# A change to a kernel

A Trainium2 kernel in raw Bass for eight cores. Each change is traced through the code before it is run; then its result is given, and at the end why.

## The inputs

From the reference program:

~~~python
D_MODEL = 1024
BATCH = 8
SEQ = 4096
DEPTH = 2
N_A = DEPTH // 2
N_B = DEPTH - N_A
CONV_WIDTH = 3
N_HEADS = 16
HEAD_DIM = D_MODEL // N_HEADS
D_FF = -(-8 * D_MODEL // (3 * 256)) * 256
Q_BLOCK = 128
N_MOD = 6
LN_EPS = 1e-5
DEEPNORM_ALPHA = (2.0 * DEPTH) ** 0.25
DEEPNORM_BETA = (8.0 * DEPTH) ** -0.25
def setup_inputs(seed: int = 0) -> dict:
    key = jax.random.key(seed)
    ks = jax.random.split(key, 24)
    D, F, H = D_MODEL, D_FF, N_HEADS
    nrm = lambda k, shape, scale: jax.random.normal(k, shape, jnp.float32) * scale
    return {
        "x": nrm(ks[0], (BATCH, SEQ, D), 1.0),
        "c": nrm(ks[1], (BATCH, D), 1.0),
        "w_ada": nrm(ks[2], (DEPTH, D, N_MOD * D), 0.5 * D ** -0.5),
        "b_ada": nrm(ks[3], (DEPTH, N_MOD * D), 0.02),
        "conv_w_in": nrm(ks[4], (N_A, D, 3 * D), D ** -0.5),
        "conv_w": nrm(ks[5], (N_A, CONV_WIDTH, D), CONV_WIDTH ** -0.5),
        "conv_w_out": nrm(ks[6], (N_A, D, D), DEEPNORM_BETA * D ** -0.5),
        "w_ada_kv": nrm(ks[7], (D, 2 * D), 0.5 * D ** -0.5),
        "b_ada_kv": nrm(ks[8], (2 * D,), 0.02),
        "w_k": nrm(ks[9], (D, D), D ** -0.5),
        "w_v": nrm(ks[10], (D, D), DEEPNORM_BETA * D ** -0.5),
        "w_f": nrm(ks[11], (D, H), D ** -0.5),
        "b_f": jax.random.uniform(ks[12], (H,), jnp.float32, 1.0, 5.0),
        "attn_w_q": nrm(ks[13], (N_B, D, D), D ** -0.5),
        "attn_w_o": nrm(ks[14], (N_B, D, D), DEEPNORM_BETA * D ** -0.5),
        "ffn_w_gate": nrm(ks[15], (DEPTH, D, F), D ** -0.5),
        "ffn_w_up": nrm(ks[16], (DEPTH, D, F), D ** -0.5),
        "ffn_w_down": nrm(ks[17], (DEPTH, F, D), DEEPNORM_BETA * F ** -0.5),
        "ln1_g": 1.0 + nrm(ks[18], (DEPTH, D), 0.02),
        "ln1_b": nrm(ks[19], (DEPTH, D), 0.02),
        "ln2_g": 1.0 + nrm(ks[20], (DEPTH, D), 0.02),
        "ln2_b": nrm(ks[21], (DEPTH, D), 0.02),
    }
~~~

## The kernel

This version passes the check below. Parts that the changes do not touch are left out, as marked.

~~~python
import numpy as np
import concourse.bass as bass
import concourse.mybir as mybir
from concourse.bass_utils import run_bass_kernel_spmd
F32 = mybir.dt.float32
BF16 = mybir.dt.bfloat16
AF = mybir.ActivationFunctionType
ALU = mybir.AluOpType
D = 1024
S = 4096
NH = 16
DFF = 2816
NFC = DFF // 128
TT = 512
NT = S // TT
KC = D // 128
# ... lines 17 to 32 left out
def build():
    nc = bass.Bass("TRN2", target_bir_lowering=False)
    pe, act, dve, pool, sp = nc.tensor, nc.scalar, nc.vector, nc.gpsimd, nc.sync
    sem = nc.alloc_semaphore
    A = nc.alloc_sbuf_tensor
    now = [0]
    def din(name, shape, dt=F32):
        return nc.dram_tensor(name, shape, dt, kind="ExternalInput").ap()
    x = din("x", [S, D])
    cT = din("cT", [128, 8])
    w_ada = din("w_ada", [2, D, 6 * D])
    b_all = din("b_all", [128, 112])
    w_ada_kv = din("w_ada_kv", [D, 2 * D])
    conv_w_in = din("conv_w_in", [D, 3 * D])
    convw = din("convw", [128, 24])
    conv_w_out = din("conv_w_out", [D, D])
    w_k = din("w_k", [D, D])
    w_v = din("w_v", [D, D])
    w_f = din("w_f", [D, NH])
    b_f = din("b_f", [NH, 1])
    w_q = din("w_q", [D, D])
    w_o = din("w_o", [D, D])
    w_gate = din("w_gate", [2, D, DFF])
    w_up = din("w_up", [2, D, DFF])
    w_down = din("w_down", [2, DFF, D])
    lnv = din("lnv", [128, 64])
    ident_in = din("ident", [128, 128])
    mask_in = din("trimask", [128, 512])
    out = nc.dram_tensor("out", [S, D], F32, kind="ExternalOutput").ap()
    AXS = [nc.dram_tensor("axs%d" % i, [NT, 128, KC * TT], F32).ap() for i in range(3)]
# ... lines 63 to 69 stand in the diff
    identb = A("identb", [128, 128], BF16)
    onesb = A("onesb", [128, 128], BF16)
    maskb = A("maskb", [128, 128], BF16)
    modT = A("modT", [128, 112], F32)
    bT = A("bT", [128, 112], F32)
    lnvt = A("lnvt", [128, 64], F32)
    cvw = A("cvw", [128, 24], F32)
    cin = A("cin", [128, 8], F32)
    cact = A("cact", [128, 8], F32)
    nbf = A("nbf", [NH, 1], F32)
    epsc = A("epsc", [128, 1], F32)
    onec = A("onec", [128, 1], F32)
    Wf = A("Wf", [128, KC, NH], BF16)
    pv = A("pv", [128, NV * 8], F32)
    carry = A("carry", [128, KC, 2], F32)
    CAR = A("CAR", [NH, 1], F32)
    arena0 = (nc.sbuf_base + 31) // 32 * 32
    def at(name, kb, shape, dt):
        return nc.alloc_sbuf_tensor_at(name, shape, dt, offset=arena0 + int(kb * 1024))
    def mvec(l, v):
        return modT[:, l * 48 + v * 8: l * 48 + v * 8 + 8]
# ... lines 91 to 96 left out
    def flat(t):
        return t[:, :, :].rearrange("p a b -> p (a b)")
# ... lines 99 to 136 left out
        dve.tensor_scalar(out=pvec(i), in0=src, scalar1=s, scalar2=None, op0=ALU.mult).then_inc(pv_s, 1)
        npv[0] += 1
    def pv_one_plus(i, src, s):
        dve.tensor_scalar(out=pvec(i), in0=src, scalar1=1.0, scalar2=s, op0=ALU.add, op1=ALU.mult).then_inc(pv_s, 1)
        npv[0] += 1
    def pv_second_norm(l):
        b = 1 + 5 * l
        pv_one_plus(b + 4, mvec(l, 4), 1.0)
        dve.wait_ge(pv_s, npv[0])
        dve.tensor_tensor(out=pvec(b + 2), in0=lvec(0, l), in1=pvec(b + 4), op=ALU.mult).then_inc(pv_s, 1)
        dve.tensor_tensor(out=pvec(b + 3), in0=lvec(1, l), in1=pvec(b + 4), op=ALU.mult).then_inc(pv_s, 1)
        npv[0] += 2
        dve.wait_ge(pv_s, npv[0])
        dve.tensor_tensor(out=pvec(b + 3), in0=pvec(b + 3), in1=mvec(l, 3), op=ALU.add).then_inc(pv_s, 1)
        npv[0] += 1
    c_a_out = [sem("c_aout%d" % i) for i in range(3)]
    c_h_out = sem("c_hout")
    ada_ev = sem("ada_ev")
    m_in = sem("m_in")
    wf_in = sem("wf_in")
# ... lines 157 to 163 stand in the diff
    def load_first_values(h):
        sp.dma_start(out=VB0[h % 6][:, :, :], in_=VSd[h, :, 0:TT // 128, :]).then_inc(kv0_in[h % 6], 16)
    Wq = at("Wq", 28, [128, KC, D], BF16)
    Wo = at("Wo", 144, [128, KC, D], BF16)
    def stage_conv():
        acc = [at("acc%d" % i, 4 * i, [128, 1024], F32) for i in range(2)]
        stg = [at("mstg%d" % i, 8 + 4 * i, [128, 1024], F32) for i in range(5)]
        Win = at("Win", 28, [128, 2, 3, KC, 512], BF16)
        Wout = at("Wout", 76, [128, KC, D], BF16)
        XT = at("XT", 92, [128, 4, D], F32)
        H = at("H", 108, [128, KC, TT], BF16)
        H2 = at("H2", 116, [128, KC, TT], BF16)
        Z = at("Z", 124, [128, KC, TT], BF16)
        U = [at("U%d" % i, 132 + 2.125 * i, [128, TT + 2], F32) for i in range(2)]
        VSb = [at("VSb%d" % i, 136.25 + 2 * i, [128, TT], F32) for i in range(2)]
        CV = [at("CV%d" % i, 140.25 + 2 * i, [128, TT], F32) for i in range(2)]
        AXs = [at("AX%d" % i, (162, 178, 146)[i], [128, KC, TT], F32) for i in range(3)]
        RB = at("RB", 194, [128, KC, TT], BF16)
        RS = at("RS", 202, [128, TT], F32)
        c_in = sem("c_in")
# ... lines 184 to 189 left out
        xT = sem("xT")
# ... lines 191 to 205 left out
        lno = sem("c_lno")
# ... lines 207 to 237 left out
        def load_x(t):
            if t > 0:
                sp.wait_ge(xT, 8 * t)
            sp.dma_start(out=XT[:, :, :], in_=x[t * TT:(t + 1) * TT, :].rearrange("(s p) d -> p s d", p=128)
                         ).then_inc(x_in, 16)
        def store(t):
            sp.wait_ge(lno, 8 * t + 8)
            sp.dma_start(out=AXS[0][t], in_=flat(AXs[t % 3])).then_inc(c_a_out[t % 3], 16)
            sp.dma_start(out=HS[0][t], in_=flat(H2)).then_inc(c_h_out, 16)
# ... lines 247 to 252 left out
            load_x(1)
            wait_w(sp, ("Win", 2, 0))
            for i in range(16, 28):
                load_ada(i)
            load_x(2)
            for i in range(28, NADA):
                load_ada(i)
            for t in range(2, NT):
                store(t - 2)
                if t + 1 < NT:
                    load_x(t + 1)
        def pool_prog():
            pool.dma_start(out=maskb[:, :], in_=mask_in[:, 0:128]).then_inc(m_in, 16)
            pool.dma_start(out=Wf[:, :, :], in_=w_f.rearrange("(kc p) n -> p kc n", p=128)).then_inc(wf_in, 16)
            pool.wait_ge(ada_acc, 11)
            for i, (n0, n) in enumerate(((0, 256), (256, 256), (512, 512))):
                for part in PARTS:
                    load_w(("Win", i, part), Win[:, n0 // 512, part, :, n0 % 512:n0 % 512 + n],
                           conv_w_in[:, part * D + n0:part * D + n0 + n].rearrange("(kc p) n -> p kc n", p=128))
            load_mat("Wout", Wout, conv_w_out)
# ... lines 273 to 283 stand in the diff
                if n == 9:
                    pool.wait_ge(yc, 8 * NT)
                load_gate_up(0, n)
            pool.wait_ge(c_a_out[1], 16 * 3)
            for n in range(8, 11):
                load_down(0, n)
        def pe_transposes(t, ch):
            if ch == 0:
                pe.wait_ge(x_in, 16 * (t + 1))
            pe_wait_bank(("cx", t, ch))
            for s_ in range(4):
                ins = pe.transpose(rbank(("cx", t, ch))[:, s_ * 128:(s_ + 1) * 128],
                                   XT[:, s_, ch * 128:(ch + 1) * 128], ident[:, :])
            ins.then_inc(xT, 1)
        def pe_ada(v):
            pe.wait_ge(ada_acc, 8 * v + 8)
            if v > 0:
                pe.wait_ge(ada_ev, v)
            if v == 5:
                pe.wait_ge(lnr, 1)
# ... lines 304 to 373 left out
        def act_transposed(t, ch):
# ... lines 375 to 377 left out
            act.wait_ge(xT, 8 * t + ch + 1)
# ... lines 379 to 394 left out
        def act_affine(t, m):
# ... lines 396 to 402 left out
            act.activation(out=ax[:, m, :], in_=ax[:, m, :], func=AF.Identity,
                           scale=aG[:, m:m + 1], bias=aB[:, m:m + 1]).then_inc(lno, 1)
# ... lines 405 to 574 left out
        def sp_next():
            sp.wait_ge(bcv, 24 * NT)
            sp.wait_ge(xT, 8 * NT)
# ... lines 578 to 604 left out
    def load_down(l, n):
        load_w(("dn", l, n), Wd[l][n // 4][:, 2 * n % 8:2 * n % 8 + 2, :],
               w_down[l][n * 256:(n + 1) * 256, :].rearrange("(f p) n -> p f n", p=128))
# ... lines 608 to 612 left out
    def stage_ffn(l, ax_in, h_in, ax_dst, gvec, aG, aB, final, before):
# ... lines 614 to 616 left out
        AX = at(q + "AX", (162, 160)[l], [128, KC, TT], F32)
# ... lines 618 to 629 left out
        a_ld = fsem("a_ld")
# ... lines 631 to 643 left out
        lno = fsem("lno")
        a_out = fsem("aout")
# ... lines 646 to 699 left out
        def pe_front(t):
            h = Hs[t % 2]
            pe.wait_ge(h_ld[t % 2], 16 * ((T0 + t) // 2 + 1))
            for f in range(NFC):
                for k in range(2):
# ... lines 705 to 708 left out
                    if t == 0 and final and f == 2 and k == 0:
                        pe.wait_ge(ot_s, NT * NH)
# ... lines 711 to 735 left out
        def pe_back(t):
# ... lines 737 to 760 left out
            if final:
                for n in range(8):
                    s_, half = n // 2, n % 2
                    if n < 2:
                        pe.wait_ge(lno, 8 * (T0 + t) + 4 + 4 * half)
                    pe_wait_bank(("fo", t, n))
                    for k in range(4):
                        ins = pe.transpose(rbank(("fo", t, n))[:, k * 128:(k + 1) * 128],
                                           AX[:, half * 4 + k, s_ * 128:(s_ + 1) * 128], ident[:, :])
# ... lines 770 to 780 left out
        def act_back(t):
            yield
            yield
            for m in range(KC):
                if t == NT - 1:
                    act.wait_ge(cen, 8 * (T0 + t) + m + 1)
                    act.activation(out=Hs[t % 2][:, m, :], in_=AX[:, m, :], func=AF.Square).then_inc(sq_s, 1)
# ... lines 788 to 798 left out
            for m in range(KC):
                act.wait_ge(nrm, 8 * (T0 + t) + m + 1)
                act.activation(out=AX[:, m, :], in_=AX[:, m, :], func=AF.Identity,
                               scale=aG[:, m:m + 1], bias=aB[:, m:m + 1]).then_inc(lno, 1)
# ... lines 803 to 860 left out
        def dve_down(t):
            a0 = A0[t]
            dve.wait_ge(a_ld, 16 * (T0 + t + 1))
            for m in range(KC):
                dve.wait_ge(yc, 8 * (T0 + t) + m + 1)
                dve.scalar_tensor_tensor(out=AX[:, m, :], in0=rbank(("fd", l, t, m))[:, :], scalar=gvec[:, m:m + 1],
                                         in1=AX[:, m, :], op0=ALU.mult, op1=ALU.add).then_inc(y_used, 1)
                if m > 0:
# ... lines 869 to 871 left out
                    dve.tensor_tensor(out=RS[:, :], in0=AX[:, 0, :] if m == 1 else RS[:, :], in1=AX[:, m, :],
                                      op=ALU.add).then_inc(acc_s, 1)
            dve_two_terms(RS, Hs[t % 2], 0, a0 + 7)
        def dve_back(t):
# ... lines 876 to 879 left out
            for m in range(KC):
                dve.scalar_tensor_tensor(out=AX[:, m, :], in0=banks[6][:, :], scalar=-1.0 / D, in1=AX[:, m, :],
# ... lines 882 to 888 left out
                dve.tensor_tensor(out=RS[:, :] if m == 0 else SQ[:, :], in0=AX[:, m, :], in1=AX[:, m, :],
# ... lines 890 to 899 left out
            for m in range(KC):
                dve.tensor_tensor(out=AX[:, m, :], in0=AX[:, m, :], in1=RS[:, :], op=ALU.mult).then_inc(nrm, 1)
# ... lines 902 to 913 left out
        def load_h(t):
            if t >= 2:
                sp.wait_ge(var_s, T0 + t - 1)
            sp.dma_start(out=flat(Hs[t % 2]), in_=h_in[t]).then_inc(h_ld[t % 2], 16)
        def store(t):
            sp.wait_ge(lno, 8 * (T0 + t) + 8)
            sp.dma_start(out=ax_dst[t], in_=flat(AX)).then_inc(a_out, 16)
# ... lines 921 to 936 left out
        def sp_prog():
# ... lines 938 to 941 left out
            sp.dma_start(out=flat(AX), in_=ax_in[0]).then_inc(a_ld, 16)
# ... lines 943 to 945 left out
            for t in range(1, NT):
                if t + 1 < NT:
                    load_h(t + 1)
                if not final:
                    store(t - 1)
                    sp.wait_ge(a_out, 16 * t)
                else:
                    sp.wait_ge(oT, 8 * t)
                sp.dma_start(out=flat(AX), in_=ax_in[t]).then_inc(a_ld, 16)
# ... lines 955 to 963 left out
            dve_down(t)
        if final:
            for back in (pe_back, act_back, dve_back):
                for _ in back(NT - 1):
                    pass
            return None
        def sp_next():
            sp.wait_ge(up_s, NFC * NT)
            sp.wait_ge(a_out, 16 * 2)
            yield
            sp.wait_ge(yc, KC * NT)
            yield
            store(NT - 1)
            sp.wait_ge(a_out, 16 * NT)
            yield
        return (lambda: pe_back(NT - 1)), (lambda: act_back(NT - 1)), (lambda: dve_back(NT - 1)), sp_next, up_s, yc
    def stage_kv(before):
        Wk = at("Wk", 44, [128, KC, D], BF16)
        Wv = at("Wv", 60, [128, KC, D], BF16)
        AXs = [at("AXk%d" % i, (0, 92)[i], [128, KC, TT], F32) for i in range(2)]
# ... lines 984 to 990 stand in the diff
        ONE16 = at("ONE16", 192, [NH, TT], F32)
        FB4 = at("FB4", 24, [NH, 4, TT], BF16)
        up_done, down_done = before[4], before[5]
        a_ld = [sem("k_ald%d" % i) for i in range(2)]
        hk_act = sem("hk_act")
        hk_dve = sem("hk_dve")
        hq_act = sem("hq_act")
        hq_dve = sem("hq_dve")
        hq_out = [sem("hq_out%d" % i) for i in range(2)]
        f_s = sem("k_f")
        lf_s = sem("k_lf")
        nf_s = sem("k_nf")
        fb_s = sem("k_fb")
        fb_out = sem("k_fbout")
        k_s = sem("k_k")
        kev_act = sem("k_kev_act")
        kev_dve = sem("k_kev_dve")
        k_out = [sem("k_kout%d" % i) for i in range(2)]
# ... lines 1009 to 1015 stand in the diff
        qA, qB = pvec(13), mvec(1, 0)
        KS4 = KSd[:, 0:64, :].rearrange("(pr a) d t -> a d pr t", a=2)
        VS4 = VSd.rearrange("h p j c -> p h j c")
        for c in range(NT):
            take(("kf", c))
            for pr in range(KC):
                take(("kk", c, pr))
            for n in range(8):
                take(("kv", c, n))
        def free_k(c, pr):
            n = 8 * c + pr
            pe.wait_ge((kev_act, kev_dve)[n % 2], n // 2 + 1)
        def free_v(c, n):
            n = 8 * c + n
            pe.wait_ge((vev_act, vev_dve)[n % 2], n // 2 + 1)
        freed["kf"] = lambda c: pe.wait_ge(lf_s, 2 * c + 1)
        freed["kk"] = free_k
        freed["kv"] = free_v
        def pe_tile(c):
            HKV = HKVs[c % 2]
# ... lines 1036 to 1040 left out
            for kc in range(KC):
                ins = pe.matmul(rbank(("kf", c))[0:NH, :], Wf[:, kc, :], HKV[:, kc, :], start=(kc == 0), stop=(kc == KC - 1))
# ... lines 1043 to 1065 left out
        def act_hkv(c):
            AX, HKV = AXs[c % 2], HKVs[c % 2]
            act.wait_ge(a_ld[c % 2], 16 * (c // 2 + 1))
            if c >= 2:
                act.wait_ge(v_s, 8 * (c - 1))
            for ch in range(0, KC, 1 if c == 0 else 2):
                act.activation(out=HKV[:, ch, :], in_=AX[:, ch, :], func=AF.Identity,
# ... lines 1073 to 1078 left out
                               scale=qA[:, ch:ch + 1], bias=qB[:, ch:ch + 1]).then_inc(hq_act, 1)
        def act_tile(c):
            act.wait_ge(f_s, c + 1)
            if c > 0:
                act.wait_ge(nf_s, c)
            act.activation(out=LF[:, :], in_=rbank(("kf", c))[0:NH, :], func=AF.Exp, scale=-1.0,
                           bias=nbf[:, 0:1]).then_inc(lf_s, 1)
            act.wait_ge(lf_s, 2 * c + 1)
            act.activation(out=LF[:, :], in_=LF[:, :], func=AF.Ln, bias=1.0).then_inc(lf_s, 1)
            act_hq(c)
            yield
            if c >= 2:
                act.wait_ge(k_out[c % 2], 32 * (c // 2))
            for pr in range(0, KC, 2):
                act.wait_ge(k_s, 8 * c + pr + 1)
                act.activation(out=KTs[c % 2][:, pr, :], in_=rbank(("kk", c, pr))[:, :],
                               func=AF.Copy).then_inc(kev_act, 1)
                yield
                yield
            if c + 1 < NT:
                act_hkv(c + 1)
# ... lines 1100 to 1110 stand in the diff
                yield
        def dve_hkv(c):
            AX, HKV = AXs[c % 2], HKVs[c % 2]
            dve.wait_ge(a_ld[c % 2], 16 * (c // 2 + 1))
            if c >= 2:
                dve.wait_ge(v_s, 8 * (c - 1))
            for ch in range(1, KC, 2):
                dve.tensor_scalar(out=HKV[:, ch, :], in0=AX[:, ch, :], scalar1=kvA[:, ch:ch + 1],
                                  scalar2=kvB[:, ch:ch + 1], op0=ALU.mult, op1=ALU.add).then_inc(hk_dve, 1)
        def dve_hq(c):
            dve.wait_ge(a_ld[c % 2], 16 * (c // 2 + 1))
            if c == 0:
                dve.wait_ge(f_s, 1)
            if c >= 2:
                dve.wait_ge(hq_out[c % 2], 16 * (c // 2))
            for ch in range(1, KC, 2):
                dve.tensor_scalar(out=HQs[c % 2][:, ch, :], in0=AXs[c % 2][:, ch, :], scalar1=qA[:, ch:ch + 1],
                                  scalar2=qB[:, ch:ch + 1], op0=ALU.mult, op1=ALU.add).then_inc(hq_dve, 1)
        def dve_gate(c):
            dve.wait_ge(lf_s, 2 * c + 2)
# ... lines 1131 to 1147 left out
            dve.tensor_copy(out=FB4[:, 3, :], in_=NR[:, :]).then_inc(fb_s, 1)
        def dve_tile(c):
            if c == 0:
                dve.memset(ONE16[:, :], 1.0).then_inc(init_s, 1)
                dve.memset(CAR[:, :], 0.0).then_inc(init_s, 1)
                dve.memset(FB4[:, 0, :], -1.0).then_inc(init_s, 1)
            dve_hq(c)
            yield
            dve_gate(c)
            if c >= 2:
                dve.wait_ge(k_out[c % 2], 32 * (c // 2))
            for pr in range(1, KC, 2):
                yield
                yield
                dve.wait_ge(k_s, 8 * c + pr + 1)
                dve.tensor_copy(out=KTs[c % 2][:, pr, :], in_=rbank(("kk", c, pr))[:, :]).then_inc(kev_dve, 1)
            if c + 1 < NT:
                dve_hkv(c + 1)
            for n in range(1, 8, 2):
                yield
# ... lines 1168 to 1178 stand in the diff
            load_mat("Wk", Wk, w_k)
# ... lines 1180 to 1187 stand in the diff
                pool.wait_ge(hq_dve, 4 * c + 4)
                pool.dma_start(out=HQd[c], in_=flat(HQs[c % 2])).then_inc(hq_out[c % 2], 16)
                pool.wait_ge(fb_s, 5 * c + 5)
                pool.dma_start(out=KSd[:, 64:68, c * TT:(c + 1) * TT], in_=FB4[:, :, :]).then_inc(fb_out, 16)
            for q in range(4):
                wait_w(pool, ("Wq", q))
                wait_w(pool, ("Wo", q))
            pool.wait_ge(fb_out, 16 * NT)
            for i in range(2):
                pool.wait_ge(hq_out[i], 16 * (NT // 2))
        def sp_prog():
            ends = before[3]()
            for c in range(2):
                next(ends)
                sp.dma_start(out=flat(AXs[c]), in_=AXS[1][c]).then_inc(a_ld[c], 16)
            for c in range(NT):
                if c == 2:
                    next(ends)
                if c == NT - 1:
                    sp.wait_ge(hk_act, 4 * c + 4)
                    sp.wait_ge(hk_dve, 4 * c - 4)
                    sp.wait_ge(hq_act, 4 * c)
# ... lines 1210 to 1217 stand in the diff
                    sp.wait_ge(hk_act, 4 * c + 8)
                    sp.wait_ge(hk_dve, 4 * c)
                    sp.wait_ge(hq_act, 4 * c + 4)
                    sp.wait_ge(hq_dve, 4 * c + 4)
                    sp.dma_start(out=flat(AXs[c % 2]), in_=AXS[1][c + 2]).then_inc(a_ld[c % 2], 16)
                sp.wait_ge(kev_act, 4 * c + 4)
                sp.wait_ge(kev_dve, 4 * c + 4)
                for a in range(2):
                    sp.dma_start(out=KS4[a, :, :, c * TT:(c + 1) * TT],
                                 in_=KTs[c % 2][a * 64:(a + 1) * 64, :, :]).then_inc(k_out[c % 2], 16)
                if c == NT - 1:
                    sp.wait_ge(k_s, 8 * NT)
                    for h in range(6):
                        load_first_values(h)
                for s_ in range(4):
# ... lines 1233 to 1243 stand in the diff
            for c in range(NT):
                yield from tile(c)
        weave(all_tiles(pe_tile), halved(before[0]()), 1, now)
        act_hkv(0)
        weave(all_tiles(act_tile), halved(before[1]()), 1, now)
        weave(all_tiles(dve_tile), halved(before[2]()), 1, now)
        return v_s, v_out, fb_out, k_out, hq_out, hk_act, hk_dve, vev_act, vev_dve
    def stage_attn(v_done, v_stored, f_stored, k_stored, hq_stored, hk_act, hk_dve, vev_act, vev_dve):
        ax_stored = fsem("aout")
        AX = at("AXa", 160, [128, KC, TT], F32)
        HQs = [at("HQ%d" % i, 16 * i, [128, KC, TT], BF16) for i in range(2)]
        QTs = [at("QT%d" % i, (92, 116)[i], [68, NH, TT], BF16) for i in range(2)]
# ... lines 1256 to 1268 stand in the diff
        q_s = sem("a_q")
        q_ev = sem("a_qev")
        s_s = sem("a_s")
        exp_s = sem("a_exp")
        pv_s = sem("a_pv")
        rl_s = sem("a_rl")
        tr_s = sem("a_tr")
        ot_ev = sem("a_otev")
        y_used = sem("a_y")
        rb_r = sem("a_rb")
        mean_s = sem("a_mean")
        mn_s = sem("a_mn")
        q_act = sem("a_qact")
        sq_s = sem("a_sq")
        h4_s = sem("a_h4")
        kv_in = [sem("kvin%d" % i) for i in range(3)]
        kvh_in = [sem("kvhin%d" % i) for i in range(6)]
        HALF = range(NH, 4 * NH)
        cen = sem("a_cen")
        var_s = sem("a_var")
# ... lines 1289 to 1295 stand in the diff
        base = [0]
        for c in range(NT):
            base.append(base[-1] + NH * NG[c])
        STEP = [1, 1, 1] + [2] * (NT - 3)
        def until(p):
            while now[0] < p:
                yield
        def group(c, k):
            if k < 2 * c:
                return [(2 * k, 0, 0), (2 * k + 1, 0, TT)]
            if k == 2 * c:
                return [(4 * c, 0, 0), (4 * c + 1, 128, TT), (4 * c + 3, 384, TT + 384)]
            return [(4 * c + 2, 256, 0)]
        def width(c, k):
            return 2 * TT if k <= 2 * c else 256
        VALUE, TURN = 2, 5
        def heads(g):
            if g < NH:
                return KB0[g % 6], VB0[g % 6], kv0_in[g % 6], 32 * (g // 6 + 1)
            if g in HALF:
                s = (g - NH) % 6
                return (KB[s // 2][:, s % 2 * (S // 2):(s % 2 + 1) * (S // 2)],
                        VB[s // 2][:, s % 2 * (S // 256):(s % 2 + 1) * (S // 256), :], kvh_in[s], 32 * ((g - NH) // 6 + 1))
            s = (g - 4 * NH) % 3
            return KB[s], VB[s], kv_in[s], 32 * ((g - 4 * NH) // 3 + 1)
        def reader_before(g):
            if g < NH:
                return g - 6
            if g in HALF:
                return g - 6 if g - 6 in HALF else -1
            if g < 4 * NH + 3:
                return max(b for b in HALF if (b - NH) % 6 // 2 == g - 4 * NH)
            return g - 3
        def locate(i):
            c = max(k for k in range(NT) if base[k] <= i)
            return c, (i - base[c]) // NG[c], (i - base[c]) % NG[c]
        def ends_head(i):
            c, h, k = locate(i)
            return k == NG[c] - 1
        def ends_pair(i):
            return ends_head(i) and locate(i)[1] % 2 == 1
        C0 = [8 * min(c, 2) + 16 * max(c - 2, 0) for c in range(NT)]
        def at_slot(c, s):
            return base[c] + 1 + s * (NH * NG[c] - 4) // 144
        def at_q(c, k):
            if c == 0:
                return 4 + k * (NH * NG[0] - 6) // 64
            return at_slot(c, k if k < 32 else 72 + k if k < 48 else 80 + k)
        def at_y(c, k):
# ... lines 1345 to 1351 stand in the diff
        for c in range(NT):
            for pr in range(KC):
                i = base[c] + (2 * pr + 2) * NG[c] - 1 + TURN
                uses.append((i, -1, ("tr", c, pr), (i, -1)))
                if c + 1 < NT:
                    uses.append((at_q(c, 8 * pr), 0, ("q", c + 1, pr), (at_q(c, 8 * pr + 7), 0)))
            end = base[NT] + 100 if c + 1 == NT else 0
            for m in range(KC):
                uses.append((end + at_y(c, 8 * m), 1, ("y", c, m), (end + at_y(c, 8 * m + 7), 1)))
            uses.append((end + at_y(c, 64), 2, ("mean", c, 0), (end + at_y(c, 71) + 1, 1)))
            uses.append((end + at_y(c, 72), 3, ("var", c, 0), (end + at_y(c, 79), 1)))
        uses.sort(key=lambda u: u[0:2])
        last = [((-300, 0), None), ((-200, 0), None)]
        side, used_by = {}, {}
        for u in uses:
            b = min((b for b in range(2) if last[b][0] < u[0:2]), key=lambda k: last[k][0])
            side[u[2]], used_by[u[2]] = b, last[b][1]
            last[b] = (u[3], u[2])
        def sbank(key):
            return banks[6 + side[key]]
# ... lines 1372 to 1435 left out
        def pe_score(c, h, k, i):
            g = NH * c + h
# ... lines 1438 to 1454 left out
        def pe_value(c, h, k, i):
            g = NH * c + h
# ... lines 1457 to 1475 left out
        def pe_prog():
# ... lines 1477 to 1480 left out
            for i in range(base[NT] + TURN):
                now[0] = i
                if i < base[NT]:
                    pe_score(*locate(i), i)
                if 0 <= i - VALUE < base[NT]:
                    pe_value(*locate(i - VALUE), i - VALUE)
                if i >= TURN and ends_pair(i - TURN):
                    pe_turn(locate(i - TURN)[0], locate(i - TURN)[1] // 2)
                next(bg)
            flush(bg)
        def beside(back, front):
            going = []
            while now[0] < base[NT] + TURN or going:
                if now[0] in base[0:NT]:
                    c = base.index(now[0])
                    going += [front(c + 1)] if c + 1 < NT else []
                    going += [back(c - 1)] if c > 0 else []
                going = [g for g in going if next(g, 1) is None]
                yield
        def flush(bg):
            now[0] = 10 ** 6
            for _ in bg:
                pass
# ... lines 1504 to 1510 stand in the diff
            act.activation(out=PT[i % 4][:, 0:width(c, k)], in_=pairs[i % 2][:, 0:width(c, k)],
                           func=AF.Exp).then_inc(exp_s, 1)
        def act_front(c):
            for pr in range(KC if c in (1, 2, 3) else 0):
                yield from until(at_q(c - 1, 8 * pr + 7))
                act.wait_ge(q_s, 8 * c + pr + 1)
                if c == 1 and pr == 0:
                    act.wait_ge(q_one, 2)
                act.activation(out=QTs[c % 2][0:64, 2 * pr + 1, :], in_=sbank(("q", c, pr))[64:128, :], func=AF.Copy,
                               scale=0.125).then_inc(q_act, 1)
        def act_back(c):
            for m in range(KC if c < 2 else 0):
                yield from until(at_y(c, 71) + 3 + m * STEP[c + 1])
                act.wait_ge(cen, C0[c] + m + 1)
                act.activation(out=H4[:, m, :], in_=AX[:, m, :], func=AF.Square).then_inc(sq_s, 1)
            yield from until(at_y(c, 79) + 1)
            act.wait_ge(var_s, c + 1)
            if c > 0:
                act.wait_ge(nrm, 8 * c)
            act.activation(out=RS[:, :], in_=sbank(("var", c, 0))[:, :], func=AF.Ln, scale=1.0 / D,
# ... lines 1531 to 1535 left out
            for m in range(KC if c < 2 else 0):
                yield from until(at_y(c, 79) + 7 + m * STEP[c + 1])
                act.wait_ge(h4_s, 8 * c + m + 1)
                act.activation(out=AX[:, m, :], in_=AX[:, m, :], func=AF.Identity, scale=pvec(6)[:, m:m + 1],
                               bias=pvec(7)[:, m:m + 1]).then_inc(lno, 1)
        def act_prog():
            bg = beside(act_back, act_front)
            for i in range(base[NT]):
# ... lines 1544 to 1547 left out
        def dve_head(c, h, i):
            g = NH * c + h
# ... lines 1550 to 1555 left out
            d0 = (h % 2) * 64
            dve.tensor_tensor(out=OK[g // 2 % 2][:, :, d0:d0 + 64], in0=o[:, :, 0:64],
                              in1=RL[g % 2][:, :].unsqueeze(2).to_broadcast([128, 4, 64]), op=ALU.mult).then_inc(ot_s, 1)
        def dve_turned(c, pr):
            if pr == 0 and c >= 2:
                dve.wait_ge(wo_s, 8 * (c - 1))
            dve.wait_ge(tr_s, 8 * c + pr + 1)
            dve.tensor_copy(out=OTs[c % 2][:, pr, :],
                            in_=sbank(("tr", c, pr)).bitcast(BF16)[:, 0:TT]).then_inc(ot_ev, 1)
        def dve_front(c):
            QT = QTs[c % 2]
            for pr in range(KC):
                if c > 0:
                    yield from until(at_q(c - 1, 8 * pr + 7))
                dve.wait_ge(q_s, 8 * c + pr + 1)
                if pr == 0 and c < 2:
                    dve.wait_ge((ax_stored, q_one)[c], (16 * NT, 2)[c])
                for a in range(1 if c in (1, 2, 3) else 2):
                    dve.tensor_scalar(out=QT[0:64, 2 * pr + a, :], in0=sbank(("q", c, pr))[a * 64:(a + 1) * 64, :],
                                      scalar1=0.125, scalar2=None, op0=ALU.mult).then_inc(q_ev, 1)
        def dve_back(c):
# ... lines 1577 to 1585 stand in the diff
                dve.wait_ge(y_used, 8 * c + m + 1)
                dve.tensor_copy(out=H4[:, m, :], in_=AX[:, m, :]).then_inc(rb_r, 1)
            for m in range(KC):
                yield from until(at_y(c, 71) + 2 + (m * STEP[c + 1] if c + 1 < NT else m // 2))
                if m == 0:
                    dve.wait_ge(mean_s, c + 1)
                    dve.tensor_scalar(out=MN[:, :], in0=sbank(("mean", c, 0))[:, :], scalar1=-1.0 / D, scalar2=None,
                                      op0=ALU.mult).then_inc(mn_s, 1)
                    dve.wait_ge(mn_s, c + 1)
                dve.tensor_tensor(out=AX[:, m, :], in0=AX[:, m, :], in1=MN[:, :], op=ALU.add).then_inc(cen, 1)
                if c < 2:
                    continue
                dve.wait_ge(cen, C0[c] + 2 * m + 1)
                dve.tensor_tensor(out=H4[:, m, :], in0=AX[:, m, :], in1=AX[:, m, :], op=ALU.mult).then_inc(cen, 1)
            hA, hB, aG, aB = pvec(8), pvec(9), pvec(6), pvec(7)
            for m in range(KC):
                yield from until(at_y(c, 79) + (6 + m * STEP[c + 1] if c + 1 < NT else 3 + m // 2))
                if m == 0:
                    dve.wait_ge(lnr, 2 * c + 2)
                n = 8 * c + m
                dve.tensor_tensor(out=AX[:, m, :], in0=AX[:, m, :], in1=RS[:, :], op=ALU.mult).then_inc(nrm, 1)
                dve.wait_ge(nrm, n + 1)
                dve.tensor_scalar(out=H4[:, m, :], in0=AX[:, m, :], scalar1=hA[:, m:m + 1], scalar2=hB[:, m:m + 1],
# ... lines 1609 to 1613 left out
                dve.tensor_scalar(out=AX[:, m, :], in0=AX[:, m, :], scalar1=aG[:, m:m + 1], scalar2=aB[:, m:m + 1],
                                  op0=ALU.mult, op1=ALU.add).then_inc(lno, 1)
        def dve_prog():
# ... lines 1617 to 1619 left out
            for i in range(base[NT] + TURN):
                now[0] = i
                if 0 <= i - VALUE < base[NT] and ends_head(i - VALUE):
# ... lines 1623 to 1627 left out
        def sp_prog():
# ... lines 1629 to 1631 left out
            for g in (*range(6, 9), *range(NH, NH + 3), *range(9, NH), *range(NH + 3, NT * NH)):
                c, h, b = g // NH, g % NH, reader_before(g)
                if b >= 0:
                    sp.wait_ge(pv_s, base[b // NH] + (b % NH + 1) * NG[b // NH])
                if c == 0:
                    load_first_keys(h)
                    load_first_values(h)
                    continue
                n = (c + 1) * TT
                kb, vb, there, _ = heads(g)
                sp.dma_start(out=kb[:, 0:n], in_=KSd[h, :, 0:n]).then_inc(there, 16)
                sp.dma_start(out=vb[:, 0:n // 128, :], in_=VSd[h, :, 0:n // 128, :]).then_inc(there, 16)
        def load_hq(c):
            if c > 1:
                pool.wait_ge(q_s, 8 * (c - 1))
            pool.dma_start(out=flat(HQs[c % 2]), in_=HQd[c]).then_inc(hq_ld[c % 2], 16)
        def load_row(c):
            if c < 2:
                pool.wait_ge(q_one, c + 1)
            if c >= 2:
# ... lines 1652 to 1662 stand in the diff
            load_hq(0)
# ... lines 1664 to 1674 stand in the diff
                if c + 2 < NT:
                    load_hq(c + 2)
                if c == NT - 1:
                    pool.wait_ge(q_s, 8 * NT)
                    for n in range(6):
                        load_gate_up(1, n)
                    pool.wait_ge(s_s, base[NT - 1])
                    for n in range(4):
# ... lines 1683 to 1690 stand in the diff
            for n in range(4, 11):
                load_down(1, n)
            store(NT - 1)
        def sp_next():
            sp.wait_ge(wo_s, 8 * (NT - 1))
# ... lines 1696 to 1702 stand in the diff
        sp_prog()
        pe_prog()
        act_prog()
        dve_prog()
        now[0] = 0
        return (lambda: pe_back(NT - 1)), (lambda: act_back(NT - 1)), (lambda: dve_back(NT - 1)), sp_next
    ends = stage_conv()
    ends = stage_ffn(0, AXS[0], HS[0], AXS[1], mvec(0, 5), pvec(11), pvec(12), False, ends)
    ends = stage_attn(*stage_kv(ends))
    stage_ffn(1, AXS[2], HS[1], None, mvec(1, 5), lvec(2, 1), lvec(3, 1), True, ends)
    barrier()
    return nc
_NC = None
def _get_nc():
    global _NC
    if _NC is None:
        _NC = build()
    return _NC
def kernel(x, c, w_ada, b_ada, conv_w_in, conv_w, conv_w_out, w_ada_kv, b_ada_kv,
           w_k, w_v, w_f, b_f, attn_w_q, attn_w_o, ffn_w_gate, ffn_w_up, ffn_w_down,
# ... lines 1723 to 1733 left out
    shared = {
        "w_ada": f(w_ada), "b_all": f(b_all), "w_ada_kv": f(w_ada_kv),
        "conv_w_in": f(conv_w_in)[0], "convw": f(convw), "conv_w_out": f(conv_w_out)[0],
        "w_k": f(w_k), "w_v": f(w_v), "w_f": f(w_f), "b_f": f(b_f).reshape(NH, 1),
# ... lines 1738 to 1749 left out
    return np.stack([np.asarray(r["out"], dtype=np.float32).reshape(S, D) for r in res.results], axis=0)
~~~

## The check

Each version is built for the chip and then run in the instruction-level simulator with its race detector on. The run must end, and the outputs must be finite and agree with the reference within bounds. A version can fail by a data race, a semaphore race, a deadlock, NaN or inf, wrong values, a read of memory that it has not written, or a refusal by the build. The simulator fills memory that was never written with NaN and refuses most reads of bytes that still belong to an earlier tile.

## Change 1, to the kernel above

~~~diff
--- before.py
+++ after.py
@@ -63,7 +63,7 @@
     HS = [nc.dram_tensor("hs%d" % i, [NT, 128, KC * TT], BF16).ap() for i in range(2)]
     HQd = nc.dram_tensor("hqd", [NT, 128, KC * TT], BF16).ap()
     KSd = nc.dram_tensor("ksd", [NH, 68, S], BF16).ap()
-    VSd = nc.dram_tensor("vsd", [NH, 128, S // 128, 128], BF16).ap()
+    VSd = nc.dram_tensor("vsd", [NH, 128, S // 128, 66], BF16).ap()
     pair = [nc.alloc_psum_tensor("pair%d" % i, [128, 1024], F32) for i in range(4)]
     banks = [pair[i // 2][:, (i % 2) * 512:(i % 2) * 512 + 512] for i in range(8)]
     ident = A("ident_sb", [128, 128], F32)
@@ -157,7 +157,7 @@
     ot_s = sem("a_ot")
     wo_s = sem("a_wo")
     KB0 = [at("KBs%d" % i, 8 + i, [68, TT], BF16) for i in range(6)]
-    VB0 = [at("VBs%d" % i, 44 + i, [128, TT // 128, 128], BF16) for i in range(6)]
+    VB0 = [at("VBs%d" % i, 44 + i, [128, TT // 128, 66], BF16) for i in range(6)]
     kv0_in = [sem("kv0in%d" % i) for i in range(6)]
     def load_first_keys(h):
         sp.dma_start(out=KB0[h % 6][:, :], in_=KSd[h, :, 0:TT]).then_inc(kv0_in[h % 6], 16)
@@ -273,11 +273,11 @@
             pool.wait_ge(ada_ev, 6)
             for n in range(3):
                 load_gate_up(0, n)
+            pool.wait_ge(xT, 8 * NT)
+            for n in range(4, 8):
+                load_down(0, n)
             pool.wait_ge(c_a_out[2], 16 * 2)
             for n in range(4):
-                load_down(0, n)
-            pool.wait_ge(xT, 8 * NT)
-            for n in range(4, 8):
                 load_down(0, n)
             pool.wait_ge(bcv, 24 * NT)
             for n in range(3, NGU):
@@ -984,7 +984,7 @@
         HKVs = [at("HKV%d" % i, (16, 76)[i], [128, KC, TT], BF16) for i in range(2)]
         HQs = [at("HQk%d" % i, (184, 108)[i], [128, KC, TT], BF16) for i in range(2)]
         KTs = [at("KT%d" % i, (84, 136)[i], [128, KC, TT], BF16) for i in range(2)]
-        VST = [at("VST%d" % i, 124 + 4 * i, [128, NH, 128], BF16) for i in range(3)]
+        VST = [at("VST%d" % i, 124 + 2.0625 * i, [128, NH, 66], BF16) for i in range(5)]
         LF = at("LF", 198, [NH, TT], F32)
         NF = at("NF", 200, [NH, TT], F32)
         NR = at("NR", 202, [NH, TT], F32)
@@ -1009,7 +1009,7 @@
         v_s = sem("k_v")
         vev_act = sem("k_vev_act")
         vev_dve = sem("k_vev_dve")
-        v_out = [sem("k_vout%d" % i) for i in range(3)]
+        v_out = [sem("k_vout%d" % i) for i in range(5)]
         one_s = sem("k_one")
         init_s = sem("k_init")
         kvA, kvB = pvec(14), kvvec(0)
@@ -1100,11 +1100,11 @@
             for n in range(0, 8, 2):
                 v = 4 * c + n // 2
                 act.wait_ge(v_s, 8 * c + n + 1)
-                if v < 3:
-                    act.wait_ge(one_s, 3)
+                if v < 5:
+                    act.wait_ge(one_s, 5)
                 else:
-                    act.wait_ge(v_out[v % 3], 16 * (v // 3))
-                act.activation(out=VST[v % 3][:, 0:8, 0:64],
+                    act.wait_ge(v_out[v % 5], 16 * (v // 5))
+                act.activation(out=VST[v % 5][:, 0:8, 0:64],
                                in_=rbank(("kv", c, n))[:, :].rearrange("p (h d) -> p h d", d=64),
                                func=AF.Copy).then_inc(vev_act, 1)
                 yield
@@ -1168,11 +1168,11 @@
                 yield
                 v = 4 * c + n // 2
                 dve.wait_ge(v_s, 8 * c + n + 1)
-                if v < 3:
-                    dve.wait_ge(one_s, 3)
+                if v < 5:
+                    dve.wait_ge(one_s, 5)
                 else:
-                    dve.wait_ge(v_out[v % 3], 16 * (v // 3))
-                dve.tensor_copy(out=VST[v % 3][:, 8:16, 0:64],
+                    dve.wait_ge(v_out[v % 5], 16 * (v // 5))
+                dve.tensor_copy(out=VST[v % 5][:, 8:16, 0:64],
                                 in_=rbank(("kv", c, n))[:, :].rearrange("p (h d) -> p h d", d=64)).then_inc(vev_dve, 1)
         def pool_prog():
             pool.wait_ge(up_done, NFC * NT)
@@ -1180,8 +1180,8 @@
             load_mat("Wv", Wv, w_v)
             load_mat("Wq", Wq, w_q)
             pool.wait_ge(down_done, KC * NT)
-            for i in range(3):
-                pool.memset(VST[i][:, :, 64:128], 1.0).then_inc(one_s, 1)
+            for i in range(5):
+                pool.memset(VST[i][:, :, 64:66], 1.0).then_inc(one_s, 1)
             load_mat("Wo", Wo, w_o)
             for c in range(NT):
                 pool.wait_ge(hq_act, 4 * c + 4)
@@ -1210,8 +1210,8 @@
                     sp.wait_ge(hq_dve, 4 * c)
                     sp.wait_ge(k_out[0], 32)
                     sp.wait_ge(fb_out, 16)
-                    for i in range(3):
-                        sp.wait_ge(v_out[i], (32, 16, 16)[i])
+                    for i in range(4):
+                        sp.wait_ge(v_out[i], 16)
                     for h in range(6):
                         load_first_keys(h)
                 if c + 2 < NT:
@@ -1233,11 +1233,11 @@
                     v = 4 * c + s_
                     sp.wait_ge(vev_act, v + 1)
                     sp.wait_ge(vev_dve, v + 1)
-                    sp.dma_start(out=VS4[:, :, v, :], in_=VST[v % 3][:, :, :]).then_inc(v_out[v % 3], 16)
+                    sp.dma_start(out=VS4[:, :, v, :], in_=VST[v % 5][:, :, :]).then_inc(v_out[v % 5], 16)
             for i in range(2):
                 sp.wait_ge(k_out[i], 32 * (NT // 2))
-            for i in range(3):
-                sp.wait_ge(v_out[i], 16 * ((4 * NT - i + 2) // 3))
+            for i in range(5):
+                sp.wait_ge(v_out[i], 16 * ((4 * NT - i + 4) // 5))
         pool_prog()
         sp_prog()
         def all_tiles(tile):
@@ -1256,13 +1256,13 @@
         OTs = [at("OT%d" % i, (184, 176)[i], [128, KC, TT], BF16) for i in range(2)]
         H4 = at("H4", 192, [128, KC, TT], BF16)
         KB = [at("KB%d" % i, 84 - 8 * i, [68, S], BF16) for i in range(3)]
-        VB = [at("VB%d" % i, (52, 60, 108)[i], [128, S // 128, 128], BF16) for i in range(3)]
+        VB = [at("VB%d" % i, (52, 60, 108)[i], [128, S // 128, 66], BF16) for i in range(3)]
         PT = [at("PT%d" % i, 132 + 2 * i, [128, 2 * TT], BF16) for i in range(4)]
         OK = [at("OK%d" % i, 140 + i, [128, 4, 128], BF16) for i in range(2)]
         RL = [at("RL%d" % i, 142 + i, [128, 4], F32) for i in range(2)]
         RS = at("RSa", 200, [128, TT], F32)
         MN = at("MNa", 202, [128, TT], F32)
-        a_ld = sem("a_ald")
+        a_ld = [sem("a_ald%d" % i) for i in range(2)]
         hq_ld = [sem("a_hqld%d" % i) for i in range(2)]
         q_one = sem("a_qone")
         q_row = [sem("a_qrow%d" % i) for i in range(2)]
@@ -1289,7 +1289,8 @@
         lnr = sem("a_lnr")
         nrm = sem("a_nrm")
         lno = sem("a_lno")
-        a_out = sem("a_aout")
+        a_out = [sem("a_aout%d" % i) for i in range(2)]
+        HC = KC // 2
         h_out = sem("a_hout")
         g1 = mvec(1, 2)
         NG = [2 * c + 2 for c in range(NT)]
@@ -1345,7 +1346,7 @@
             if c + 1 == NT:
                 return 1 + k // 8 if k < 64 else 9 if k < 72 else 16
             if c + 2 == NT:
-                return base[c + 1] + 8 + k * (NH * NG[c + 1] - 40) // 80 + (20 if k >= 72 else 0)
+                return base[c + 1] + 8 + k * (NH * NG[c + 1] - 40) // 80 + (8 if k >= 72 else 0)
             return at_slot(c + 1, 32 + k if k < 72 else 48 + k)
         pairs = [pair[0], pair[1]]
         uses = [(pr - 100, 0, ("q", 0, pr), (pr - 100, 0)) for pr in range(KC)]
@@ -1504,7 +1505,8 @@
         def act_exp(c, h, k, i):
             act.wait_ge(s_s, i + 1)
             if i == 0:
-                act.wait_ge(v_stored[2], 16 * ((4 * NT) // 3))
+                for i in (3, 4):
+                    act.wait_ge(v_stored[i], 16 * ((4 * NT - i + 4) // 5))
                 act.wait_ge(k_stored[1], 32 * (NT // 2))
             if i >= 4:
                 act.wait_ge(pv_s, i - 3)
@@ -1577,9 +1579,11 @@
             for m in range(KC):
                 yield from until(at_y(c, 8 * m + 7))
                 if m == 0:
-                    dve.wait_ge(a_ld, 16 * c + 16)
+                    dve.wait_ge(a_ld[0], 16 * c + 16)
                     if c > 0:
                         dve.wait_ge(h_out, 16 * c)
+                if m == HC:
+                    dve.wait_ge(a_ld[1], 16 * c + 16)
                 dve.wait_ge(wo_s, 8 * c + m + 1)
                 dve.scalar_tensor_tensor(out=AX[:, m, :], in0=sbank(("y", c, m))[:, :], scalar=g1[:, m:m + 1],
                                          in1=AX[:, m, :], op0=ALU.mult, op1=ALU.add).then_inc(y_used, 1)
@@ -1652,11 +1656,19 @@
                 pool.wait_ge(s_s, base[c - 1])
             pool.dma_start(out=QTs[c % 2][64:65, :, :],
                            in_=KSd[:, 65, c * TT:(c + 1) * TT].rearrange("(o h) t -> o h t", o=1)).then_inc(q_row[c % 2], 16)
+        def ax_half(i):
+            return AX[:, i * HC:(i + 1) * HC, :].rearrange("p a b -> p (a b)")
         def store(c):
-            pool.wait_ge(lno, 8 * c + 8)
+            for i in range(2):
+                pool.wait_ge(lno, 8 * c + (i + 1) * HC)
+                pool.dma_start(out=AXS[2][c][:, i * HC * TT:(i + 1) * HC * TT], in_=ax_half(i)).then_inc(a_out[i], 16)
             pool.wait_ge(h4_s, 8 * c + 8)
-            pool.dma_start(out=AXS[2][c], in_=flat(AX)).then_inc(a_out, 16)
             pool.dma_start(out=HS[1][c], in_=flat(H4)).then_inc(h_out, 16)
+        def load_ax(c):
+            for i in range(2):
+                if c > 0:
+                    pool.wait_ge(a_out[i], 16 * c)
+                pool.dma_start(out=ax_half(i), in_=AXS[1][c][:, i * HC * TT:(i + 1) * HC * TT]).then_inc(a_ld[i], 16)
         def pool_prog():
             pool.wait_ge(hk_act, 4 * NT + 4)
             pool.wait_ge(hk_dve, 4 * NT - 4)
@@ -1664,11 +1676,11 @@
             pool.wait_ge(ax_stored, 16 * NT)
             pool.memset(QTs[0][64:68, :, :], 1.0).then_inc(q_one, 1)
             load_row(0)
-            for i in range(3):
-                pool.wait_ge(v_stored[i], 16 * ((4 * NT - i + 2) // 3))
+            for i in range(5):
+                pool.wait_ge(v_stored[i], 16 * ((4 * NT - i + 4) // 5))
             load_hq(1)
             pool.memset(QTs[1][64:68, :, :], 1.0).then_inc(q_one, 1)
-            pool.dma_start(out=flat(AX), in_=AXS[1][0]).then_inc(a_ld, 16)
+            load_ax(0)
             for c in range(NT):
                 if c + 1 < NT:
                     load_row(c + 1)
@@ -1683,8 +1695,7 @@
                         load_down(1, n)
                 if c > 0:
                     store(c - 1)
-                    pool.wait_ge(a_out, 16 * c)
-                    pool.dma_start(out=flat(AX), in_=AXS[1][c]).then_inc(a_ld, 16)
+                    load_ax(c)
             pool.wait_ge(pv_s, base[NT])
             for n in range(6, NGU):
                 load_gate_up(1, n)
@@ -1696,7 +1707,8 @@
             sp.wait_ge(h_out, 16)
             yield
             sp.wait_ge(wo_s, 8 * NT)
-            sp.wait_ge(a_out, 16 * NT)
+            for i in range(2):
+                sp.wait_ge(a_out[i], 16 * NT)
             sp.wait_ge(h_out, 16 * NT)
             yield
         pool_prog()
~~~

### Trace

1. The diff, in order.
 - VSd: last dim 128 to 66. VB0: tiles [128, 4, 66] at 44+i KiB.
 - Conv pool program: `load_down(0, 4..7)` behind `xT` now precedes `load_down(0, 0..3)` behind `c_a_out[2]`.
 - VST: 3 tiles of 4 KiB become 5 tiles [128, 16, 66] at pitch 2.0625 KiB; `v_out` becomes 5 semaphores.
 - `act_tile`/`dve_tile`: `v % 5`, `one_s` 5. Pool memsets five tiles at 64:66.
 - SP: early `v_out` waits, store index, final counts.
 - Attention: VB width 66; `a_ld` and `a_out` become pairs; `HC` = 4.
 - `at_y`: 20 to 8 for c = 6.
 - `act_exp`: at `i == 0`, a loop over `v_stored[3]` and `[4]`.
 - `dve_back`: two `a_ld` waits. Pool: `ax_half`, `store`, `load_ax`, five `v_stored` waits. `sp_next`: two `a_out` waits.

2. VST bytes. One tile is 16 × 66 × 2 = 2112 B, which is 2.0625 KiB exactly and a multiple of 32. Tile 4 ends at 124 + 5 × 2.0625 = 134.3125 KiB, below KT1 at 136 and inside the old span 124..136. VB0 shrinks to 528 B in its 1 KiB pitch, and VB to 4224 B. Nothing grows into a neighbour. `VS4[:, :, v, :]` is [128, 16, 66], matching the VST source.

3. Does any reader want columns beyond 66? `dve_head` reads `o[:, :, 0:64]`. The operand slice in `pe_value` and the read for RL are left out, so the width they take is not settled here. The `heads` slice of VB indexes only the block dim (16 of 32 blocks), which is unchanged.

4. The VST ring. For v = 0..4 both engines wait `one_s` 5, met by five memsets. At v = 5 the wait is `v_out[0]` ≥ 16, the store of v = 0; at v = 31, `v_out[1]` ≥ 96, stores 1, 6, ..., 26, six of them. SP stores v only after `vev_act` and `vev_dve` reach v + 1, and those writes waited for the preceding store on that semaphore. So two DMAs never share one semaphore in flight, the hazard the Trainium skill's DMA page warns of.

5. Final counts `16 * ((4 * NT - i + 4) // 5)`: for i = 0..4, 36//5 = 7, 35//5 = 7, 6, 6, 6, total 32. Residues of 0..31 modulo 5 agree. The early wait `range(4)` at 16 covers v = 0..3, exactly the blocks `VSd[h, :, 0:4, :]` that `load_first_values` reads. Old (32, 16, 16) covered the same four stores through three slots. Closed.

6. The reordered weight loads. `Wd[0][1]` (n = 4..7) keeps `xT` 64, and `Wd[0][0]` (n = 0..3) still has `c_a_out[2]` ≥ 32, the stores t = 2 and 5, plus the earlier wait. Win and Wout were loaded before, so the transposes counted by `xT` need nothing behind this wait. The bookkeeping in `load_w` is left out; the printed calls give it a key each.

7. `at_y` for c = 6, offsets from base[7]: 216·k//80 + 8. Mean runs 180 to 200. Var runs from 8 + 194 + 8 = 210 to 8 + 213 + 8 = 229. Transposes fall at 36, 68, ..., 196, 228, 260. Does the two-bank picker run dry? At 210 the banks last ended at 196 and 200; var takes the former. At 228 the transpose takes the mean's bank, and at 260 both are free. DVE centres row m at 199 + 2 + 2m = 201 + 2m, ahead of PE's var step at about 210 + 2.7m. Normalisation runs from 235 to 249, inside 256. Closed.

8. Split AX. `store(c)` waits `lno` 8c + 4, stores rows 0..3, then waits 8c + 8 for rows 4..7. `load_ax(c)` waits `a_out[i]` ≥ 16c, c stores of that half, before overwriting it. DVE waits `a_ld[0]` at m = 0 and `a_ld[1]` at m = 4, before its first read of row 4. H4 goes out after `h4_s` 8c + 8. `sp_next` waits for both halves of the last store. Halves are contiguous per partition, 4 × 512 elements against the same DRAM columns. Closed.

9. `act_exp(c, h, k, i)`. The parameter `i` is the step number. The changed block is `if i == 0:` then `for i in (3, 4):` with `act.wait_ge(v_stored[i], ...)`. Purpose: PT0 at 132..134 overlaps VST3's tail (to 132.25) and VST4 (132.25..134.3125). The waits are 16 × 6 each, correct for both.
 But Python loop variables are not scoped to the loop. After it, `i` is 4 for the rest of this call.

10. What follows in the same call with `i` = 4? Next is `act.wait_ge(k_stored[1], 32 * (NT // 2))`, unaffected. Then `if i >= 4: act.wait_ge(pv_s, i - 3)`: the condition is now true and emits `pv_s` ≥ 1 on ACT at step 0. Before, it was skipped for step 0. Then the Exp: `PT[i % 4]` = PT[0] and `pairs[i % 2]` = pairs[0], the same as for step 0, so the operands themselves are unharmed. The opening `s_s` wait was emitted with `i` = 0, also unharmed.

11. Can `pv_s` reach 1 without this Exp? Inside `stage_attn` the name is `sem("a_pv")`, a fresh semaphore, distinct from the modulation semaphore above. Its uses fix its meaning: `act.wait_ge(pv_s, i - 3)` guards the reuse of PT[i % 4], four steps deep; SP waits `base[...] + (h + 1) * NG`; the pool waits `base[NT]`. That is one increment per value step. Value step 0 runs on PE at loop index VALUE = 2 and consumes PT[0], which only the step-0 Exp writes and signals by `exp_s`. The body of `pe_value` is left out; its `exp_s` wait is not visible, but a value product that did not wait would read PT[0] unwritten.

12. The cycle: ACT at step 0 waits `pv_s` ≥ 1; PE's first value step waits for the Exp; the Exp sits behind ACT's wait in ACT's own in-order stream. PE can issue scores for steps 0 and 1 and then stops. DVE's first head needs that value step, and SP's later key loads need `pv_s` as well. Nothing else raises `pv_s`. For later steps the caller passes a fresh `i`, so only this one wait is wrong, but it is never satisfied.

13. Weighing. The ring counts, AX halves and bank picker hold; unseen are the `pe_value` slice and the `load_w` bookkeeping, neither of which shows a fault in printed lines. The shadowed `i` adds a wait on the consumer of the very tile that the waiting engine has yet to produce, on every schedule. The forecast is a hang at the first attention step, D; a build refusal over the 66 width is the lesser alternative.

Verdict before the run: it deadlocks (chance of passing: 3 in 100).

### Result

The version deadlocked.

~~~text
DeadlockException: Deadlock detected!
simulate(): machine quiescent with 5 timeline(s) still parked — deadlock:
  Core 0: PE waits for ACT, ACT waits for PE.
  Core 0: PE is stuck at I-15940 (EventSemaphore, just before kernel.py:1451): a_exp (Sem220) is 0 and must be >= 1. ACT I-31600 (Activation, kernel.py:1513) would add 1, but comes 1 instruction after I-31599, where ACT is stuck; 1151 more instructions would add to it.
  Core 0: ACT is stuck at I-31599 (EventSemaphore, just before kernel.py:1513): a_pv (Sem221) is 0 and must be >= 1. PE I-15955 (Matmult, kernel.py:1466) would add 1, but comes 15 instructions after I-15940, where PE is stuck; 1151 more instructions would add to it.
  Core 0: DVE is stuck at I-35223 (EventSemaphore, just before kernel.py:1554): a_pv (Sem221) is 0 and must be >= 2. PE I-15955 (Matmult, kernel.py:1466) would add 1, but comes 15 instructions after I-15940, where PE is stuck; 1151 more instructions would add to it.
  Core 0: SP is stuck at I-15492 (EventSemaphore, just before kernel.py:163): a_pv (Sem221) is 0 and must be >= 2. PE I-15955 (Matmult, kernel.py:1466) would add 1, but comes 15 instructions after I-15940, where PE is stuck; 1151 more instructions would add to it.
  Core 0: PL is stuck at I-15342 (EventSemaphore, just before kernel.py:1657): a_s (Sem219) is 2 and must be >= 32. PE I-15946 (Matmult, kernel.py:1454) would add 1, but comes 6 instructions after I-15940, where PE is stuck; 1149 more instructions would add to it.
~~~

## Trying a fix

Steps 9 to 12 found this fault. In the message, ACT at I-31599 waits for a_pv (Sem221) of at least 1, which is `i - 3` with `i` left at 4 by `for i in (3, 4):`. PE at I-15940 waits for a_exp of at least 1 from I-31600. The loop needs a name of its own.

~~~diff
--- before.py
+++ after.py
@@ -1506,6 +1506,6 @@
             act.wait_ge(s_s, i + 1)
             if i == 0:
-                for i in (3, 4):
-                    act.wait_ge(v_stored[i], 16 * ((4 * NT - i + 4) // 5))
+                for r in (3, 4):
+                    act.wait_ge(v_stored[r], 16 * ((4 * NT - r + 4) // 5))
                 act.wait_ge(k_stored[1], 32 * (NT // 2))
             if i >= 4:
~~~

With the loop variable named `r`, `i` stays 0 at step 0, the wait on `pv_s` is not emitted, and the Exp can run. Both waits on `v_stored` keep their counts of 96. The risk is a second fault that the deadlock hid: the width of 66 in the left-out lines of `pe_value`, the split of `AX` into halves, or the new `at_y` offset. The trace found the printed counts of these sound, so a pass is likely. Chance of passing: 85 in 100.

The patched version passed the check.

The patched version passed, which confirms that the rebound `i` was the fault. The race detector found no fault in the other parts; the patched version was not run on a chip. The patch cures the fault and gives up no part of the change: both `v_stored` waits stay. In the forecast, "The trace found the printed counts of these sound" does not cover the width, since step 3 left what `pe_value` takes "not settled".

## Why change 1 failed

The rule is from Python scoping: the variable of a `for` loop outlives its loop, so every later use of that name in the call sees its last value until the name is rebound. When the builder runs, that value decides which waits are emitted. The earlier kernel had no inner loop: one `act.wait_ge(v_stored[2], ...)` left `i` at 0.

A chip would be harmed too (not run): the waits are instructions in the program, and the Trainium skill's page on debugging hangs lists an unsatisfiable set of semaphore waits as a cause of hangs.

The trace in hindsight. The forecast was right. Steps 9 to 12 decided it.

The message adds a detail to step 12. The first value step does stand behind the Exp, but the wait that stops PE comes before it. PE is parked at I-15940, ahead of the Matmult I-15946 that would raise `a_s`, in the third score; the first value step's I-15955 comes later. Its "scores for steps 0 and 1" agrees with `a_s` at 2.

Step 11 rested on the left-out body of `pe_value`; the message bears out that value Matmults raise `a_pv`, 1152 times in all, which equals `base[NT]`.

The doubts over the 66 width in step 3 and `load_w` in step 6 are settled for the check by the patched version, which keeps both.

To carry over. When a change adds a loop inside a builder function, check whether the loop variable reuses a parameter or other local name that later lines of the call read. If it does, recompute each later condition, count and operand with the value the loop leaves behind.
